# A change to a kernel

A Trainium2 kernel in raw Bass. Each change is traced through the code before it is run; then its result is given, and at the end why.

## The inputs

From the reference program:

~~~python
D_MODEL = 1024
BATCH = 1
SEQ = 1024
DEPTH = 1
DEC_BATCH = 8
DEC_SEQ = 16
PAST_LEN = 256
CHUNK = 64
QBLOCK = 128
HEAD_DIM = 64
N_HEADS = D_MODEL // HEAD_DIM
GROUP_HEADS = N_HEADS // 4
SB_HEADS = GROUP_HEADS
SWA_HEADS = GROUP_HEADS
SWA_KV_HEADS = max(1, SWA_HEADS // 2)
SWA_GROUP = SWA_HEADS // SWA_KV_HEADS
WINDOW = 128
DIFF_HEADS = GROUP_HEADS
DIFF_QK_DIM = HEAD_DIM // 2
FOX_HEADS = GROUP_HEADS
D_FF = 4 * D_MODEL
PLE_DIM = 256
NUM_BUCKETS = 32
MAX_DISTANCE = 128
T5_HEADS = SWA_HEADS + DIFF_HEADS
RMS_EPS = 1e-6
NEG_INF = -1e30
IN_WIDTHS = ((SB_HEADS * HEAD_DIM,) * 3
             + (SWA_HEADS * HEAD_DIM, SWA_KV_HEADS * HEAD_DIM, SWA_KV_HEADS * HEAD_DIM)
             + (DIFF_HEADS * HEAD_DIM,) * 3
             + (FOX_HEADS * HEAD_DIM,) * 3
             + (FOX_HEADS,))
D_IN = sum(IN_WIDTHS)
kernel_name = "hybrid_streaming_encoder_step"
_drawn_inputs = setup_inputs
def setup_inputs(seed: int = 0) -> dict:
    key = jax.random.key(seed)
    ks = jax.random.split(key, 26)
    nrm = lambda k, shape, sc: jax.random.normal(k, shape, jnp.float32) * sc
    wk = min(WINDOW, PAST_LEN)
    return {
        "x_prompt": nrm(ks[0], (BATCH, SEQ, D_MODEL), 1.0),
        "x_sample": nrm(ks[1], (DEC_BATCH, DEC_SEQ, D_MODEL), 1.0),
        "cache_a_kv": nrm(ks[2], (DEPTH, DEC_BATCH, PAST_LEN, 2, SB_HEADS, HEAD_DIM), 1.0),
        "cache_b_kv": nrm(ks[3], (DEPTH, DEC_BATCH, wk, 2, SWA_KV_HEADS, HEAD_DIM), 1.0),
        "cache_c_kv": nrm(ks[4], (DEPTH, DEC_BATCH, PAST_LEN, 2, DIFF_HEADS, HEAD_DIM), 1.0),
        "cache_d_kv": nrm(ks[5], (DEPTH, DEC_BATCH, PAST_LEN, 2, FOX_HEADS, HEAD_DIM), 1.0),
        "cache_d_logf": jax.nn.log_sigmoid(2.0 + nrm(ks[6], (DEPTH, DEC_BATCH, PAST_LEN, FOX_HEADS), 0.5)),
        "p_prompt": nrm(ks[7], (DEPTH, BATCH, SEQ, PLE_DIM), 1.0),
        "p_sample": nrm(ks[8], (DEPTH, DEC_BATCH, DEC_SEQ, PLE_DIM), 1.0),
        "g_attn": 1.0 + nrm(ks[9], (DEPTH, D_MODEL), 0.05),
        "w_in": nrm(ks[10], (DEPTH, D_MODEL, D_IN), D_MODEL ** -0.5),
        "b_f": 2.0 + nrm(ks[11], (DEPTH, FOX_HEADS), 0.1),
        "swa_sinks": nrm(ks[12], (DEPTH, SWA_HEADS), 0.5),
        "lam_q": nrm(ks[13], (DEPTH, 2, DIFF_QK_DIM), 0.1),
        "lam_k": nrm(ks[14], (DEPTH, 2, DIFF_QK_DIM), 0.1),
        "diff_gain": 1.0 + nrm(ks[15], (DEPTH, HEAD_DIM), 0.05),
        "rel_bias": nrm(ks[16], (NUM_BUCKETS, T5_HEADS), 0.1),
        "w_out": nrm(ks[17], (DEPTH, D_MODEL, D_MODEL), D_MODEL ** -0.5),
        "g_mlp": 1.0 + nrm(ks[18], (DEPTH, D_MODEL), 0.05),
        "w_up": nrm(ks[19], (DEPTH, D_MODEL, D_FF), D_MODEL ** -0.5),
        "w_down": nrm(ks[20], (DEPTH, D_FF, D_MODEL), D_FF ** -0.5),
        "w_ple_gate": nrm(ks[21], (DEPTH, D_MODEL, D_MODEL), D_MODEL ** -0.5),
        "w_ple_proj": nrm(ks[22], (DEPTH, PLE_DIM, D_MODEL), PLE_DIM ** -0.5),
        "g_final": 1.0 + nrm(ks[23], (D_MODEL,), 0.05),
    }
def setup_inputs(seed=0):
    import zlib
    import numpy as np
    out = dict(_drawn_inputs(seed))
    spreads = {}
    factors = {'cache_d_logf': 6.569, 'swa_sinks': 8.0, 'lam_q': 3.683, 'lam_k': 6.49, 'diff_gain': 3.221}
    for name, (base, spread) in spreads.items():
        noise = np.random.default_rng([zlib.crc32(name.encode()), seed]).standard_normal(out[name].shape)
        drawn = base * np.exp(spread * noise) if base else spread * noise
        out[name] = __import__('jax').numpy.asarray(drawn.astype(out[name].dtype))
    for name, factor in factors.items():
        out[name] = (out[name] * factor).astype(out[name].dtype)
    return out
~~~

## The kernel

This version passes the check below. Parts that the changes do not touch are left out, as marked.

~~~python
from contextlib import ExitStack
import concourse.bass as bass
from concourse import mybir
F32 = mybir.dt.float32
F32R = mybir.dt.float32r
ALU = mybir.AluOpType
ACT = mybir.ActivationFunctionType
AX = mybir.AxisListType
P = 128
D = 1024
SEQ = 1024
DEC_B, DEC_S, PAST = 8, 16, 256
# ... lines 13 to 37 left out
def encoder(nc, i, o):
    with ExitStack() as ctx:
# ... lines 40 to 391 left out
        with ExitStack() as mem:
# ... lines 393 to 399 left out
            tw = sb("rows_twice", [P, TW, 4, 2 * HD])
# ... lines 401 to 423 left out
            NAMES = {
# ... lines 425 to 436 left out
                "twice": "VectorE: rows of keys or queries stand twice",
# ... lines 438 to 448 left out
            JOBS = [(g, e) for g in GROUPS for e in range(2)]
            NT = TILES * len(JOBS)
# ... lines 451 to 469 left out
            UNITS = [(i, m) for i in range(NT) for m in range(2 if group(i) == "C" else 1)]
# ... lines 471 to 479 left out
            ORDER, AFTER = prep_chunks(0), {}
            for i_ in range(NT):
                ORDER += [("tile", i_, b) for b in range(0, blocks(i_), 4)]
                AFTER[i_] = []
                nxt, t_ = i_ // TILES + 1, i_ % TILES
                if nxt < len(JOBS) and 1 <= t_ <= 5:
                    AFTER[i_] = prep_chunks(nxt)[2 * t_ - 2:2 * t_]
                ORDER += AFTER[i_]
# ... lines 488 to 492 left out
            per = {**{n: 16 * len(JOBS) for n in ("rows_k", "rows_q", "rows_c")}, "job_in0": 16 * sum(map(loads, GROUPS)), "turned": len(ORDER), "s_full": len(UNITS),
                   "b_max": 2 * TILES, "m_ready": len(UNITS) - 2 * TILES, "e_ready": len(UNITS) - 2 * TILES,
                   "bd_ready": len(JOBS), "ot_full": len(JOBS), "ot_read": len(JOBS), "o_full": NT, "o_read": NT,
                   "o_sum": 2 * TILES, "b_sink": 2 * TILES, "o_recip": 6 * TILES, "prep_hi": PREPS, "twice": PREPS,
# ... lines 497 to 504 left out
            def at(name, k):
                return (NT if name == "o_full" else 1) + per[name] * turn_of["j"] + k
# ... lines 507 to 560 left out
            with nc.Block() as block:
                @block.sync
                def _(sp):
                    sp.wait_ge(primed_sem, 1)
                    def body(j):
                        for job, (g, e) in enumerate(JOBS):
# ... lines 567 to 576 left out
                            sp.wait_ge(q["twice"], at("twice", PREP[prep_chunks(job - 1)[-1]] + 1 if job else 0))
# ... lines 578 to 602 left out
                def _(pool):
                    for name in NAMES:
                        pool.sem_inc(q[name], NT if name == "o_full" else 1)
# ... lines 606 to 644 left out
                def _(act):
# ... lines 646 to 702 left out
                    def body(j):
# ... lines 704 to 706 left out
                        for s in range(NT + 4):
                            if 1 <= s <= NT and group(s - 1) == "A":
                                stick_weights(s - 1)
                            g = group(s) if s < NT else None
                            if 2 <= s < NT + 2:
# ... lines 712 to 714 left out
                            if 2 <= s < NT + 2:
                                for chunk in AFTER[s - 2]:
# ... lines 717 to 719 left out
                            if s + 1 < NT and group(s + 1) == "A":
                                softplus(s + 1)
                            if 2 <= s < NT + 2 and is_sample(s - 2):
# ... lines 723 to 735 left out
                def _(dve):
# ... lines 737 to 739 left out
                    def twice(chunk):
                        _, job, what, x = chunk
                        g, e = JOBS[job]
                        k = PREP[chunk]
                        pieces = [(kr, SAMPLE, 1), (qr, SAMPLE, 1)] if what == "m" else [({"k": kr, "q": qr, "c": kc}[what], x, 4)]
                        if what != "m" and x == 0:
                            dve.wait_ge(q[f"rows_{what}"], at(f"rows_{what}", 16 * (job + 1)))
                        dve.wait_ge(q["turned"], at("turned", WHERE[PREP_LIST[k - TW]] + 1 if k >= TW else 0))
                        d = HD // 2 if g == "C" else HD
                        y0 = 0
                        for src, y, ny in pieces:
                            last = nc.vector.tensor_copy(tw[:, k % TW, y0:y0 + ny, :].rearrange("p y (m u d) -> p (y m) u d", u=2, d=d),
                                                         src[:, y:y + ny, :].rearrange("p y (m d) -> p (y m) d", d=d).unsqueeze(2)
                                                         .broadcast_to((P, ny * HD // d, 2, d)))
                            y0 += ny
                        last.then_inc(q["twice"], 1)
# ... lines 756 to 807 left out
                        g, x, n = group(i), i % 2, keys(i)
                        for m in range(2 if g == "C" else 1):
                            u = UNIT[(i, m)]
                            col = 24 + 2 * x + m if g == "C" else x
                            dve.wait_ge(q["s_full"], at("s_full", u + 1))
                            src = S[u % 2]
                            if gated(i):
                                wait_weights_free(dve, i)
                                src = probs(i)
                                nc.vector.scalar_tensor_tensor(src[:, 0:n], S[u % 2][:, 0:n], fq[:, odd(i), i % TILES:i % TILES + 1], cs[odd(i)][:, 0:n],
                                                               ALU.add, ALU.subtract).then_inc(q["f_scores"], 1)
                                dve.wait_ge(q["f_scores"], at("f_scores", sum(gated(y) for y in range(i + 1))))
                            if g != "B":
                                nc.vector.tensor_reduce(st_[:, col:col + 1], src[:, 0:n], AX.X, ALU.max, negate=True).then_inc(q["m_ready"], 1)
                            else:
                                nc.vector.tensor_reduce(st_[:, 40 + i % 4:41 + i % 4], src[:, 0:n], AX.X, ALU.max, negate=True).then_inc(q["b_max"], 1)
                    def maximum_with_sink(i):
                        dve.wait_ge(q["b_max"], at("b_max", tiles_before(i, "B") + 1))
                        nc.vector.tensor_tensor(st_[:, i % 2:i % 2 + 1], st_[:, 40 + i % 4:41 + i % 4], nhs[:, odd(i):odd(i) + 1], ALU.min).then_inc(q["m_ready"], 1)
                    def sum1_reciprocal(i):
                        x, sum1 = i % 2, 29 + 2 * (i % 4)
                        dve.wait_ge(q["e_ready"], unit_at("e_ready", i, 1))
                        nc.vector.reciprocal(st_[:, 16 + x:17 + x], st_[:, sum1:sum1 + 1]).then_inc(q["c_recip"], 1)
                    def map_factor(i):
                        x, sum0 = i % 2, 28 + 2 * (i % 4)
                        dve.wait_ge(q["c_recip"], at("c_recip", tiles_before(i, "C") + 1))
                        nc.vector.scalar_tensor_tensor(st_[:, 18 + x:19 + x], st_[:, sum0:sum0 + 1], lam[:, 1:2], st_[:, 16 + x:17 + x],
                                                       ALU.mult, ALU.mult).then_inc(q["c_lam"], 1)
                    def combine(i):
                        x, n = i % 2, keys(i)
                        p0, p1 = pr[2 * x][:, 0:n], pr[2 * x + 1][:, 0:n]
                        dve.wait_ge(q["c_lam"], at("c_lam", tiles_before(i, "C") + 1))
                        nc.vector.scalar_tensor_tensor(p0, p1, st_[:, 18 + x:19 + x], p0, ALU.mult, ALU.add).then_inc(q["c_ready"], 1)
                    def sum_with_sink(i):
                        dve.wait_ge(q["e_ready"], unit_at("e_ready", i, 0))
                        nc.vector.tensor_tensor(st_[:, 44 + i % 4:45 + i % 4], st_[:, 8 + i % 4:9 + i % 4], st_[:, 12 + i % 4:13 + i % 4], ALU.add).then_inc(q["o_sum"], 1)
                    def sum_reciprocal(i):
                        if group(i) == "B":
                            col = 44 + i % 4
                            dve.wait_ge(q["o_sum"], at("o_sum", tiles_before(i, "B") + 1))
                        else:
                            col = 28 + 2 * (i % 4) if group(i) == "C" else 8 + i % 4
                            dve.wait_ge(q["e_ready"], unit_at("e_ready", i, 0))
                        nc.vector.reciprocal(st_[:, 48 + i % 4:49 + i % 4], st_[:, col:col + 1]).then_inc(q["o_recip"], 1)
                    def out(i):
                        g, e, t, x = group(i), odd(i), i % TILES, i % 2
                        dst, src = ob[:, e, t, :], OP[:, HD * x:HD * (x + 1)]
                        dve.wait_ge(q["o_full"], at("o_full", i + 1))
                        if t == 0:
                            dve.wait_ge(q[f"stored{e}"], at(f"stored{e}", 16 * (i // TILES // 2)))
                        if g == "A":
                            nc.vector.tensor_copy(dst, src).then_inc(q["o_read"], 1)
                            return
                        dve.wait_ge(q["o_recip"], at("o_recip", tiles_before(i, "BCD") + 1))
                        nc.vector.tensor_scalar(dst, src, st_[:, 48 + i % 4:49 + i % 4], None, ALU.mult).then_inc(q["o_read"], 1)
                    def norm(e):
                        ssq = st_[:, 52:52 + TILES]
                        dve.wait_ge(q["n_sq"], at("n_sq", e + 1))
                        nc.vector.tensor_reduce(ssq, osq[:, :, :], AX.X, ALU.add).then_inc(q["n_sum"], 1)
                        dve.wait_ge(q["n_sum"], at("n_sum", e + 1))
                        nc.vector.tensor_scalar(ssq, ssq, 1.0 / HD, EPS, ALU.mult, ALU.add).then_inc(q["n_mean"], 1)
                    def body(j):
                        first = prep_chunks(0)
                        for k in range(len(first) + 2):
                            if k < len(first):
                                twice(first[k])
                            if k >= 2:
                                prep(first[k - 2])
                        for s in range(NT + 4):
                            of_c = 1 <= s <= NT and group(s - 1) == "C"
                            g_out = group(s - 3) if 3 <= s < NT + 3 else None
                            if g_out == "B":
                                sum_with_sink(s - 3)
                            if s < NT:
                                (stick_breaking if group(s) == "A" else maximum)(s)
                            if of_c:
                                sum1_reciprocal(s - 1)
                            if g_out in ("B", "C", "D"):
                                sum_reciprocal(s - 3)
                            if s < NT and group(s) == "B":
# ... lines 888 to 897 stand in the diff
                                evacuate_tile(nc.vector, nc.vector.tensor_copy, s - 2)
                            if 2 <= s < NT + 2:
                                for chunk in AFTER[s - 2]:
                                    prep(chunk)
                            nxt = s // TILES + 1
                            if s % TILES == 6 and nxt < len(JOBS) and JOBS[nxt][0] != "A":
                                (sample_gates if JOBS[nxt][0] == "D" else bias)(nxt)
                            if s >= 6 and is_sample(s - 6) and group(s - 6) == "C":
                                norm(odd(s - 6))
                    heads_loop(dve, body)
                    for k in range(RAW):
                        split_lo(B_OUT, k)
                @block.tensor
                def _(pe):
                    pe.wait_ge(primed_sem, 1)
                    pe.wait_ge(a_set, 1)
                    def carry_wait():
                        pe.sem_inc(pe_passed, 1)
                    def prep(chunk):
                        _, job, what, x = chunk
                        n = WHERE[chunk]
                        bank = TB[n % 3]
                        wait_read(pe, n - 3)
                        pe.wait_ge(q["twice"], at("twice", PREP[chunk] + 1))
                        carry_wait()
                        for y in range(2 if what == "m" else 4):
                            last = nc.tensor.transpose(bank[:, y * P:(y + 1) * P], tw[:, PREP[chunk] % TW, y, :], ident)
                        last.then_inc(q["turned"], 1)
                    def added(i):
                        g, e, n = group(i), odd(i), keys(i)
                        if is_sample(i) and g == "D":
                            return [(0, bs[:, e, :])]
                        if g in "AD":
                            if is_sample(i):
                                return [(n - DEC_S, msk[:, C_TSA:C_TSA + DEC_S])]
                            m = C_SA if g == "A" else C_CA
                            return [(n - P, msk[:, m:m + P])]
                        if is_sample(i):
                            return [(n - P - DEC_S, bs[:, e, 0:P + DEC_S])]
                        w = min(n, 2 * P)
                        if n - w < 512 < n:
                            return [(n - w, bi[:, e, 0:P]), (512, bi[:, e, P:2 * P])]
                        return [(n - w, bi[:, e, 2 * P - w:2 * P])]
                    def scores(i):
                        g, e, t, n, job = group(i), odd(i), i % TILES, keys(i), i // TILES
                        if t == 0:
                            own = [WHERE[c] for c in prep_chunks(job)]
                            for n_ in sorted({n_ % 3: n_ for n_ in sorted(own)}.values()):
                                wait_read(pe, n_)
                            if g in "BC":
                                pe.wait_ge(q["bias_ready"], at("bias_ready", job - 1))
                            if g == "D":
                                pe.wait_ge(q["f_ready"], at("f_ready", e + 1))
                        for m in range(2 if g == "C" else 1):
                            u = UNIT[(i, m)]
                            if u < 2:
                                pe.wait_ge(q["e_ready"], at("e_ready", 0))
                            elif group(UNITS[u - 2][0]) == "A":
                                pe.wait_ge(q["a_logw"], at("a_logw", tiles_before(UNITS[u - 2][0], "A") + 1))
                            else:
                                pe.wait_ge(q["e_ready"], unit_at("e_ready", *UNITS[u - 2]))
                            own = slice(HD * m, HD * m + HD) if g == "C" else slice(0, P)
                            dst = S[u % 2]
                            if is_sample(i):
                                w = max(n, 2 * P)
                                for b in range(DEC_B):
                                    for part in range(2):
                                        nc.tensor.matmul(dst[:, 0:w], qz[own, e, P * b:P * (b + 1)], ks[part][own, e, b, 0:w],
                                                         start=(b, part) == (0, 0), stop=False, skip_group_check=True)
                            else:
                                k0 = P * first_block(i)
                                for c in range(0, n, 512):
                                    w = max(min(512, n - c), 2 * P)
                                    for part in range(2):
                                        nc.tensor.matmul(dst[:, c:c + w], qt[own, e, P * t:P * (t + 1)], kt[part][own, e, k0 + c:k0 + c + w],
                                                         start=part == 0, stop=False, skip_group_check=True)
                            for c, mat in added(i):
                                last = nc.tensor.matmul(dst[:, c:c + mat.shape[-1]], ident, mat, start=False, stop=True, skip_group_check=True)
                            last.then_inc(q["s_full"], 1)
                    def turn_tile(i):
# ... lines 978 to 1014 left out
                    def body(j):
# ... lines 1016 to 1018 left out
                        for s in range(NT + 2):
                            if s + 1 < NT:
                                scores(s + 1)
                            if 1 <= s <= NT:
# ... lines 1023 to 1025 left out
                            if 1 <= s <= NT:
                                for chunk in AFTER[s - 1]:
# ... lines 1028 to 1483 left out
~~~

## The check

Each version is built for the chip and then run in the instruction-level simulator with its race detector on. The run must end, and the outputs must be finite and agree with the reference within bounds. A version can fail by a data race, a semaphore race, a deadlock, NaN or inf, wrong values, a read of memory that it has not written, or a refusal by the build. The simulator fills memory that was never written with NaN and refuses most reads of bytes that still belong to an earlier tile.

## Change 1, to the kernel above

~~~diff
--- before.py
+++ after.py
@@ -888,10 +888,11 @@
                                 maximum_with_sink(s)
                             if of_c:
                                 map_factor(s - 1)
-                                combine(s - 1)
                             if s < NT:
                                 for chunk in AFTER[s]:
                                     twice(chunk)
+                            if of_c:
+                                combine(s - 1)
                             if 3 <= s < NT + 3:
                                 out(s - 3)
                             if 2 <= s < NT + 2 and group(s - 2) == "A":
~~~

### Trace

1. The single hunk is in the VectorE `body(j)`. `combine(s - 1)` moves from directly after `map_factor(s - 1)` to after the loop that calls `twice(chunk)` over `AFTER[s]`, and still runs only if `of_c`. Touched by order only: `pr[2x]`, `pr[2x+1]`, `st_` column 18+x, `tw`, and semaphores `c_lam`, `c_ready`, `twice`, `turned`, `rows_*`. No shape, count or index changes.

2. Operands and names. `combine` reads `p1`, `st_[:, 18 + x:19 + x]` and `p0`, and writes `p0`. `twice` writes `tw` from `kr`, `qr` or `kc`. No printed line of `twice` touches `st_` or `pr`, so neither block feeds the other.

3. Waits of `combine`. The only one is `c_lam` at `tiles_before(i, "C") + 1`, satisfied by `map_factor(s - 1)`, which still precedes it. The wait moves with the instruction, which matters because the Trainium skill's Vector page says a pointer scalar read right after its writer on the same engine is stale without a semaphore. Putting copies in between harms nothing.

4. Counts. `c_ready` still gets one increment per C tile in tile order. `twice` gets its increments in the same chunk order. These are different semaphores, so exchanging them shifts no threshold.

5. Can a `twice` that now stands ahead of `combine(s - 1)` wait for something needing `combine(s - 1)`? It waits on `turned` at `WHERE[PREP_LIST[k - TW]] + 1`. TensorE turns in `ORDER`: tile i, then `AFTER[i]`. For a C tile the turn must consume the combined weights (the body of `turn_tile` is left out), so `AFTER[s-1]` is turned only after `combine(s-1)`. Each AFTER slice holds up to two chunks. With TW = 2, k-TW lies in `AFTER[s-1]`: a cycle. With TW = 3, the second chunk of `AFTER[s]` meets the same cycle. With TW = 4, k-TW lies in `AFTER[s-2]`, which needs only `combine(s-2)`, issued a step earlier. TW itself is in left-out lines.

6. Does printed code bound TW? Take local tile 2 of a causal group such as A, with three blocks, so one `ORDER` entry since blocks go in fours. The order there is A1[0], A1[1], tile 2, A2[0], A2[1]. TensorE `prep` calls `wait_read(pe, n - 3)`: A2[0] needs A1[0] read, and A2[1] needs A1[1] read. VectorE runs `prep` for `AFTER[s - 2]`, so AFTER[1] is evacuated at the end of step 3, after `twice` of AFTER[3] in that step. If both engines' `prep` calls share the reading of a chunk, TW = 2 or 3 would make `twice(AFTER[3][1])` wait for A2[1] or A2[0], hence for A1's read, which stands later on VectorE. The starting kernel would already hang, but it passes. This points to TW of at least 4, on the assumption that `wait_read` needs VectorE's part.

7. Run with TW = 4 in a C job, local s = 3: chunks 4 and 5 of the next job wait for chunks 0 and 1, in AFTER[1], turned after tile 1. `combine` of tile 1 was issued at step 2. The banks of chunks 0 and 1 need reads three places back in `ORDER`, at tile 1 or before, and the chunk reads among those were issued earlier. At s = 1, k-4 lies in the previous job's slices, several tiles back. At s = 5, the lookback reaches AFTER[3] or earlier. No circle forms.

8. `rows_*` waits. SP reloads after `q["twice"]` reaches the last chunk of job-1, an event well before `AFTER[s]` of the current job. The other SP waits are left out; a store wait would need an `out`, and `out(s - 1)` stands at step s+2, already behind these `twice` calls. That leaves no printed route from rows to `combine(s - 1)`.

9. Could anyone have used `twice` as evidence that `combine` finished? TensorE `prep` waits on `twice` and reads only `tw` and `ident`. SP waits on it before refilling row buffers. Readers of the combined weights in `pr` have their own signal, `c_ready`. `out(s - 3)` still follows `combine` and touches `ob`, `OP` and `st_` columns 48 to 51. The first `s` with no chunk in `AFTER[s]` leaves the instruction order unchanged.

10. Weighing: data, counts and operand rules are untouched. The riskiest point is the `turned` wait of `twice` now ahead of `combine(s - 1)`; it is closed by `dve.wait_ge(q["turned"], ...)` looking back TW chunks, with TW inferred as at least 4. If TW were smaller, a deadlock would come first. The forecast is a pass, with deadlock as the remaining risk.

Verdict before the run: it passes the check (chance of passing: 86 in 100).

### Result

The version passed the check.

## Why change 1 passed

A near version failed with a data race:

~~~text
RaceCondition: Single-core race (core 0)
WRITE(rows_twice) without proper synchronization with prior op WRITE(rows_twice) which is DVE instruction #145, but this WRITE is only synchronized with DVE instructions through #143.
Prior Instruction I-4394 : DVE TensorCopy wait:S[att_turned]>=R[DVE_tmp_4391] out=[dt.float32@rows_twice_set+512:[[2048, 128], [1, 512]]] in=[dt.float32@k_rows_set:[[576, 128], [64, 4], [0, 2], [1, 64]]]  update:S[att_twice]++1
Current Instruction I-4401 : DVE TensorCopy wait:S[att_turned]>=R[DVE_tmp_4391] out=[dt.float32@rows_twice_set+512:[[2048, 128], [1, 512]]] in=[dt.float32@k_rows_set:[[576, 128], [64, 4], [0, 2], [1, 64]]]  update:S[att_twice]++1
~~~

From that version to this one:

~~~diff
--- before.py
+++ after.py
@@ -894,7 +894,4 @@
                             if of_c:
                                 combine(s - 1)
-                            if s < NT:
-                                for chunk in AFTER[s]:
-                                    twice(chunk)
                             if 3 <= s < NT + 3:
                                 out(s - 3)
~~~

The rule comes from the code and the message: each write to a `tw` slot must wait until the transposes have read what the slot held. `twice(chunk)` does this with `dve.wait_ge(q["turned"], at("turned", WHERE[PREP_LIST[k - TW]] + 1 if k >= TW else 0))`, which holds once per chunk. The passing version calls it once per chunk in `AFTER[s]`, now ahead of `combine(s - 1)`.

The easiest break was a circle: `twice` waiting for a turn that needs the combine behind it. The message gives `rows_twice` a partition step of 2048 elements; at 4 * 128 = 512 per slot, TW is 4. The lookback from `AFTER[s]` inside a job thus reaches `AFTER[s - 2]`, whose turns do not need `combine(s - 1)`.

The near version kept a second loop over `AFTER[s]` after `combine(s - 1)`. I-4394 and I-4401 have the same source, the same output at offset 512 (slot 1) and the same wait register: the same chunk copied twice. The repeated `turned` threshold was already met and orders nothing against the first copy, DVE instruction #145; synchronization reaches only #143. Removing that loop leaves one write per turn of the slot. The repeats would also add extra `twice` increments; no run got that far.

On a chip. No chip run of this version is shown, and a pass in the simulator leaves that open.

The trace in hindsight. The forecast was right. Steps 5 to 7 decided it: the lookback of `turned` with TW = 4 avoids `combine(s - 1)`. Step 6 inferred TW of at least 4 from an assumed reading of the left-out `wait_read`; the message's 2048 divided by 512 confirms exactly 4. Step 5 took `turn_tile`'s dependence on the combined weights from left-out lines, and step 8 left SP's other waits open. The pass settles that these form no deadlock in the simulator. Step 4 rightly found the `twice` increments unchanged in chunk order, which the near version's repeated calls would break.

To carry over. When a producer call on an in-order queue moves ahead of another consumer's work, recount how many slots back its free-slot wait looks, and check that the call stands exactly once, since a repeated threshold does not order a second write after the first.
